# A change to a kernel

A Trainium2 kernel in raw Bass. Each change is traced through the code before it is run; then its result is given, and at the end why.

## The inputs

From the reference program:

~~~python
D_MODEL = 1024
BATCH = 1
SEQ = 256
DEPTH = 1
CHUNK = 64
MIX_WIDTH = D_MODEL
POOL_WIDTH = D_MODEL // 2
POOL_GROUPS = 4
POOL_GROUP_DIM = POOL_WIDTH // POOL_GROUPS
POOL_WINDOWS = (2, 4, 8, 16)
GDN_WIDTH = MIX_WIDTH - POOL_WIDTH
GDN_HEADS = 4
GDN_HEAD_DIM = GDN_WIDTH // GDN_HEADS
CONV_WIDTH = 4
D_FF = 4 * D_MODEL
EPS = 1e-6
IN_WIDTH = POOL_WIDTH + 4 * GDN_WIDTH + 2 * GDN_HEADS
DEPTH_2 = 2
N_MIXERS = 2
N_LAYERS_A = (DEPTH_2 + 1) // 2
N_LAYERS_B = DEPTH_2 // 2
SGU_BLOCK = 128
SGU_WIDTH = 2 * D_MODEL
SGU_GROUPS = 16
SGU_GROUP_DIM = SGU_WIDTH // SGU_GROUPS
RWKV_HEAD_DIM = 64
RWKV_HEADS = D_MODEL // RWKV_HEAD_DIM
DECAY_LORA = 64
AAA_LORA = 64
MV_LORA = 32
GATE_LORA = 128
FFN_HIDDEN = 4 * D_MODEL
RMS_EPS = 1e-6
LN_EPS = 1e-5
GN_EPS = 64e-5
_drawn_inputs = setup_inputs
def setup_inputs(seed=0):
    out = dict(first_inputs(seed))
    for name, value in second_inputs(seed + 1).items():
        if name != "x":
            out[name + "_2"] = value
    return out
def setup_inputs(seed=0):
    import zlib
    import numpy as np
    out = dict(_drawn_inputs(seed))
    spreads = {}
    factors = {'norm_mix': 2.822,
     'gdn_norm': 6.502,
     'norm_mlp': 3.088,
     'sgu_b_in_2': 4.931,
     'sgu_ln_g_2': 3.876,
     'sgu_ln_b_2': 8.0,
     'rwkv_w_lora_a_2': 8.0,
     'rwkv_w_lora_b_2': 8.0,
     'rwkv_a0_2': 5.141,
     'rwkv_ln_g_2': 5.074,
     'rwkv_ln_b_2': 8.0}
    for name, (base, spread) in spreads.items():
        noise = np.random.default_rng([zlib.crc32(name.encode()), seed]).standard_normal(out[name].shape)
        drawn = base * np.exp(spread * noise) if base else spread * noise
        out[name] = __import__('jax').numpy.asarray(drawn.astype(out[name].dtype))
    for name, factor in factors.items():
        out[name] = (out[name] * factor).astype(out[name].dtype)
    return out
~~~

## The kernel

This version passes the check below. Parts that the changes do not touch are left out, as marked.

~~~python
from contextlib import ExitStack
import concourse.bass as bass
import numpy as np
from concourse import mybir
F32 = mybir.dt.float32
F32R = mybir.dt.float32r
ALU = mybir.AluOpType
ACT = mybir.ActivationFunctionType
AX_X = mybir.AxisListType.X
P = 128
T = 256
D = 1024
# ... lines 13 to 18 left out
NPOOL, NGDN = 4, 4
# ... lines 20 to 25 left out
UNIT = 2048
# ... lines 27 to 45 left out
    ("rwkv_ln_b", 8), ("a_log", 4), ("dt_bias", 4),
]:
# ... lines 48 to 54 stand in the diff
    ("ident", P), ("upper", P), ("upper_strict", P), ("neg_upper_strict", P), ("lower_strict", P),
    ("levels", len(LEVELS) * P), ("cum", P + 1), ("heads", P), ("pool_head", 64), ("quads", P // 32),
]:
    CMATS[_name] = (_at, _n)
    _at += _n
NCM = _at
# ... lines 61 to 78 left out
class Chain:
    def __init__(self, engine, semaphore):
        self.engine, self.semaphore, self.n = engine, semaphore, 0
    def add(self, instruction):
        instruction.then_inc(self.semaphore, 1)
        self.n += 1
        return self.n
    def settle(self, n=None):
        self.engine.wait_ge(self.semaphore, self.n if n is None else n)
# ... lines 88 to 90 left out
def build_on(ctx, nc, dram, out, last_phase):
    def sb(name, shape, dtype=F32):
        return ctx.enter_context(nc.sbuf_tensor("sb_" + name, shape, dtype))
    def sem(name):
        return ctx.enter_context(nc.semaphore(name))
# ... lines 96 to 104 left out
    cm = sb("constants", [P, NCM])
# ... lines 106 to 114 left out
    over_hid = place("over_hidden", 2 * UNIT, [P, UNIT])
# ... lines 116 to 120 left out
    banks = ctx.enter_context(nc.psum_tensor("banks", [P, 4096], F32))
    bank = [banks[:, 512 * b:512 * b + 512] for b in range(8)]
    def carve(start, *shape):
        n = int(np.prod(shape))
        assert start + n <= ARENA, (start, n, ARENA)
        v = arena[:, start:start + n]
        if len(shape) == 2:
            v = v.rearrange("p (a b) -> p a b", b=shape[1])
        elif len(shape) == 3:
            v = v.rearrange("p (a b c) -> p a b c", b=shape[1], c=shape[2])
        return v
# ... lines 132 to 140 left out
    ident, ones = cmat("ident"), sb("ones", [P, P])[:, :]
    level_mask = lambda l: cmat("levels", LEVELS.index(l))
    f32 = lambda ap: ap.bitcast(F32)
    two = lambda ap: ap.rearrange("p (a b) -> p a b", a=2)
    def over(ap, n):
        return ap.rearrange("p (a b) -> p a b", a=1).broadcast_to([P, n, ap.shape[1]])
# ... lines 147 to 154 left out
    act_chain, dve_chain, pool_chain = sem("act_chain"), sem("dve_chain"), sem("pool_chain")
    vec_in, cm_in, ab_in, wpool_in = (sem(n) for n in (
        "vectors_in", "constants_in", "ab_weights_in", "pool_weights_in"))
# ... lines 158 to 166 stand in the diff
    A_WO, A_FFN3 = A_RWKV + 32, A_RWKV + 40
    sq_done = sem("squares")
    ss_done = sem("square_sums")
# ... lines 170 to 174 left out
    g_ready, gsum_ps, decay_done = sem("log_decays"), sem("decay_sums_in_psum"), sem("decays")
    decay_mask, at_done = sem("masked_decays"), sem("attention")
    conv_first, conv_done, silu_done = sem("first_tap"), sem("convolved"), sem("activated")
    box_sum = sem("trailing_sums")
    kqn_done, prod_ps = sem("keys_queries_normalised"), sem("products_in_psum")
    tr_ps, tr_done = sem("transposed_in_psum"), sem("transposed")
    pool_sum, pool_ps = sem("pooled"), sem("pool_mixed_in_psum")
    step_ps, step_sb = sem("step_in_psum"), sem("step_taken")
    z_done = sem("gate_z")
    lt_ready = sem("l_transposed")
    inv_lt, inv_x_ps, inv_x, inv_d_ps = (sem(n) for n in (
        "inv_level", "inv_x_psum", "inv_x", "inv_d_psum"))
    inv_wt, inv_t_ps, inv_w = sem("inv_wt"), sem("inv_t_psum"), sem("inv_w")
# ... lines 188 to 193 left out
    MX = Buffers()
    MX.pre, MX.pre_v = carve(0, 8, T + 3), carve(14424, 4, T + 3)
    MX.WT, MX.mix = carve(0, 8, P), carve(1040, 4, T)
    MX.pu = carve(2072, 4, T + 16)
    MX.qkv = carve(3160, 12, T)
    MX.z, MX.box = carve(6232, 4, T), carve(6232, 4, T)
    MX.ET, MX.R = carve(7256, 8, P), carve(7256, 8, P)
    MX.AT = carve(8280, 8, P)
    MX.LT, MX.GS = carve(9304, 8, P), carve(9304, 8, P)
# ... lines 203 to 209 stand in the diff
    MX.qg = sb("keys_by_token", [P, 4, P])
    MX.rB = carve(15460, T)
    MX.wpool = carve(15716, 4, P)
    MX.wab = carve(16228, KT, 8)
# ... lines 214 to 222 stand in the diff
    wab_hi, wab_lo = sb("ab_high", [P, KT, 8], F32R), sb("ab_low", [P, KT, 8], F32R)
    def by_k(w):
# ... lines 225 to 237 left out
    FB.sq = carve(2048, KT, T)
# ... lines 239 to 244 left out
    SG.sq = [carve(4096, KT, T), carve(6144, KT, T)]
    SG.ws = carve(8192, GT, P)
    SG.bv = carve(10240, SGU_E)
    SG.T = carve(12288, GT, P)
# ... lines 249 to 278 left out
    RW = Buffers()
    RW.H = carve(0, KT, T + 1)
    RW.V = carve(0, KT, T)
    RW.XS = carve(2056, KT, T)
    RW.XK = carve(10248, KT, T)
    RW.w0, RW.lb = over_hid[:, 0:D], over_hid[:, D:2 * D]
    RW.g_lb = carve(5128, D)
    RW.IP = carve(6152, KT, CH, P)
    RW.HW = carve(6152, T)
    RW.K = carve(8200, KT, T)
    RW.sq = carve(0, KT, T)
    RW.prev = [carve(4104 + T * i, T) for i in range(2)]
    RW.A = carve(10248, KT, T)
    RW.LD = carve(12296, CH, D)
    RW.R = carve(12296, KT, T)
    RW.PC = carve(14344, KT, CH, P + 1)
    RW.HG = carve(16408, T)
    RW.a = over_hid[:, :].rearrange("p (a b) -> p a b", b=T)
    RW.la_raw = arena[:, 12288:14336]
    RW.la_sc = [carve(4104 + 4096 * i, KT, 2 * P) for i in range(2)]
    RW.omm, RW.omka, RW.kk1k = carve(16664, 48), carve(16712, 8), carve(16720, 8)
    RW.pz, RW.stats, RW.mv, RW.rs = (carve(16728, 8), carve(16736, 8, 6), carve(16784, 8, 2), carve(16800, 8, 1))
    part = lambda o, n: over_act[:, o:o + n * P].rearrange("p (a b) -> p a b", b=P)
    second = lambda s, h: raw[s][:, 1024 * h:1024 * h + 1024].rearrange("p (a b) -> p a b", b=P)
    RW.W, RW.X, RW.L5, RW.L6 = part(0, 8), part(1024, 8), part(2048, 8), part(3072, 8)
    RW.AK, RW.RK = [second(0, 0), carve(6152, 8, P)], [second(0, 1), carve(7176, 8, P)]
    RW.RB, RW.WTs = [second(3, 0), carve(14344, 8, P)], [second(3, 1), second(1, 0)]
    RW.YN = [a.rearrange("p a b -> p (a b)")[:, 0:512].rearrange("p (a b) -> p a b", b=RN) for a in RW.RB]
    RW.RHS, RW.SA = carve(15368, 8, RN), carve(15880, 8, RN)
    RW.BON = raw[2][:, 0:512].rearrange("p (a b) -> p a b", b=T)
    RW.tok, RW.Z = MX.qg, sb("state", [P, 2, P])
    MX.part = RW.Z[:].rearrange("p a b -> p (a b)")
    NB, NM = 32, 32
    blocks = lambda v: v.rearrange("p (a b) -> p a b", b=NB)
    RW.DB, RW.LB, RW.WB = blocks(arena[:, 4104:5128]), blocks(arena[:, 6152:7176]), blocks(arena[:, 7176:8200])
    RW.WTB, RW.WWB = RW.DB, blocks(raw[2][:, 1024:2048])
    RW.rB = RW.Z[:].rearrange("p a b -> p (a b)")
    RW.KF, RW.part = RW.tok[:].rearrange("p a b -> p (a b)").rearrange("p (a b) -> p a b", b=T), RW.Z[:].rearrange("p a b -> p (a b)")
    RW.vtok = RW.XS.rearrange("p a b -> p (a b)").rearrange("p (m n) -> p m n", m=CH)
# ... lines 318 to 348 left out
    ps_at = lambda q, name: len(PE_TAIL) * q + PE_TAIL.index(name) + 1
    act_at = lambda q, name: len(ACT_TAIL) * q + ACT_TAIL.index(name) + 1
# ... lines 351 to 357 stand in the diff
        def load(u, s, srcs, i=None, i_step=0):
            if i is None:
# ... lines 360 to 363 left out
            for dst, src in srcs:
                sp.dma_start(dst, src).then_inc(landed[s], 16)
# ... lines 366 to 400 left out
        def load_sgu():
            sp.wait_ge(x_done, X_MIX + 4)
            for dst, src in ((SG.ws[:], dram["w_s_t"]), (SG.bv[:], every(dram["sgu_b_in_2"][0:1, SGU_E:])),
                             (SG.T[:].rearrange("p a b -> p (a b)"), every(dram["sgu_b_s_2"].rearrange("a g i -> a (g i)")))):
                sp.dma_start(dst, src).then_inc(sgu_in, 16)
# ... lines 406 to 411 left out
        for h in range(2):
            sp.dma_start(x[:, 4 * h:4 * h + 4, :],
                         dram["x_t"].rearrange("(k p) t -> p k t", p=P)[:, 4 * h:4 * h + 4, :]).then_inc(x_in[h], 16)
        for j, c in enumerate(IN_COLS):
# ... lines 416 to 421 left out
            if j == 2:
                sp.dma_start(cm[:], dram["constants"]).then_inc(cm_in, 16)
# ... lines 424 to 438 left out
        if on["rwkv"]:
            for q in range(3):
                for c in range(4):
                    inner(U_RKV + 4 * q + c, rkv_v[(1, 0, 2)[q]], c)
                    if (q, c) == (0, 3):
                        sp.wait_ge(w_used, U_LORA)
                        for dst, src in ((RW.lb[0:64, :], dram["rwkv_w_lora_b_2"][0]),
                                         (RW.w0, every(dram["rwkv_w0_2"][0:1, :])),
                                         (RW.lb[64:P, :], dram["rwkv_a_lora_b_2"][0])):
                            sp.dma_start(dst, src).then_inc(lora_in, 16)
# ... lines 449 to 463 left out
    def _(pool):
        chain = Chain(pool, pool_chain)
        pool.memset(MX.pre[:, :, 0:3], 0.0)
        pool.memset(MX.pre_v[:, :, 0:3], 0.0)
        pool.memset(MX.pu[:, :, 0:16], 0.0).then_inc(edges_set, 1)
        chain.add(pool.memset(MX.Wb, 0.0))
# ... lines 470 to 499 stand in the diff
            src = MX.pu[:, g, :]
            for d in range(g + 1):
                w = 1 << d
                lo = 2 * w - 1
                chain.settle()
                if d < g:
                    dst = MX.doubling[d % 2]
                    chain.add(pool.tensor_tensor(dst[:, lo:], src[:, lo:], src[:, lo - w:T + 16 - w], ALU.add))
                    src = dst
                else:
                    pool.tensor_tensor(MX.box[:, g, :], src[:, 16:], src[:, 16 - w:T + 16 - w], ALU.add)\
                        .then_inc(box_sum, 1)
                    pool.wait_ge(box_sum, g + 1)
# ... lines 513 to 528 left out
    def _(act):
        chain = Chain(act, act_chain)
        def high(u, i=None):
            s = u % RING
            if type(i) is int:
                u, i = u + 4 * i, None
            if i is None:
                act.wait_ge(landed[s], landed_value(u))
                if u >= RING:
                    act.wait_ge(w_used, u - RING + 1)
            else:
                act.wait_ge(landed[s], i * 16 + landed_value(u))
                act.wait_ge(w_used, i * 4 + (u - RING + 1))
            nc.scalar.activation(whi[s][:], raw[s][:], ACT.Copy).then_inc(hi_done, 1)
        def rsqrt_of_sums(dst, ps, n, eps=EPS):
# ... lines 544 to 554 left out
        for k in range(KT):
            act.wait_ge(x_in[k // 4], 16)
            nc.scalar.activation(act_hi[:, k, :], x[:, k, :], ACT.Copy, scale=vcol("norm_mix", k)).then_inc(a_hi, 1)
# ... lines 558 to 567 stand in the diff
        act.wait_ge(const_set, 1)
        rsqrt_of_sums(MX.rB, bank[7][:, 0:T], D).then_inc(r_done, 1)
        s = MX.s
        def first_tap(i):
            act.wait_ge(proj_out, CONV_UNITS[i] + 1)
            for t in (2 * i, 2 * i + 1):
                pre = MX.pre[:, t, :] if t < 8 else MX.pre_v[:, t - 8, :]
                nc.scalar.activation(MX.qkv[:, t, :], pre[:, 3:T + 3], ACT.Copy, scale=tap_weight(t, 0))\
                    .then_inc(conv_first, 1)
        def silu(i):
            act.wait_ge(conv_done, 2 * i + 2)
            kq = MX.qkv[:, 2 * i:2 * i + 2, :]
            nc.scalar.activation(kq, kq, ACT.Silu).then_inc(silu_done, 1)
            if i < 4:
                act.wait_ge(silu_done, i + 1)
                nc.scalar.activation(MX.sq[:, 2 * i:2 * i + 2, :], kq, ACT.Square).then_inc(sq_done, 1)
# ... lines 584 to 605 stand in the diff
        high(3)
        high(4)
        first_tap(1)
# ... lines 609 to 613 left out
        chain.add(nc.scalar.activation(s[5], s[1], ACT.Exp, scale=-1.0))
        chain.add(nc.scalar.activation(s[4][:, 0, :], vcol("a_log", 0, 4), ACT.Exp))
        chain.settle()
        chain.add(nc.scalar.activation(s[2], s[2], ACT.Exp, scale=-1.0))
        chain.settle()
# ... lines 619 to 621 left out
        act.wait_ge(log_g, 1)
        act.wait_ge(cm_in, 16)
        for m in range(CH):
            for h in range(4):
# ... lines 626 to 640 stand in the diff
            rows = slice(32 * b, 32 * b + 32)
# ... lines 642 to 670 stand in the diff
        scale_of(3)
        for m in range(CH):
            act.wait_ge(tr_ps, 2 + m)
            nc.scalar.activation(MX.Vt[:, 4 * m:4 * m + 4, :], bank[2 + m][:].rearrange("p (a b) -> p a b", a=4),
                                 ACT.Copy).then_inc(tr_done, 1)
        high(11)
        act.wait_ge(step_ps, 2)
        nc.scalar.activation(MX.S[:], bank[7][:].rearrange("p (a b) -> p a b", a=4), ACT.Copy).then_inc(step_sb, 1)
        high(12)
        for g in range(NPOOL):
# ... lines 681 to 683 left out
            nc.scalar.activation(act_hi[:, g, :], two(bank[2 + g // 2][:])[:, g % 2, :], ACT.Copy,
                                 scale=vcol("pool_scale", g)).then_inc(a_hi, 1)
# ... lines 686 to 688 left out
        for h in range(2):
            act.wait_ge(step_ps, 5 + h)
            nc.scalar.activation(MX.R[:].rearrange("p (a c) b -> p a (c b)", a=4)[:, 2 * h:2 * h + 2, :],
                                 two(bank[h][:]), ACT.Square).then_inc(sq_done, 1)
        high(13)
        for h in range(2):
            act.wait_ge(ss_done, 6 + h)
            rsqrt_of_sums(MX.rko[:, 2 * h:2 * h + 2, :], two(bank[6 + h][:]), P).then_inc(r_done, 1)
        for h in range(NGDN):
            act.wait_ge(step_sb, 5 + h)
            nc.scalar.activation(act_hi[:, 4 + h, :], MX.mix[:, h, :], ACT.Copy).then_inc(a_hi, 1)
# ... lines 700 to 702 left out
        def mlp(j):
            u0, xd, h0 = FFN_U[j], FFN_X[j], FFN_H[j]
            for k in range(KT):
# ... lines 706 to 713 left out
                nc.scalar.activation(act_hi[:, k, :], x[:, k, :], ACT.Copy, scale=vcol(FFN_G[j], k)).then_inc(a_hi, 1)
# ... lines 715 to 717 left out
            nc.scalar.activation(FB.sq[:], x[:], ACT.Square).then_inc(sq_done, 1)
# ... lines 719 to 812 left out
        if on["rwkv"]:
# ... lines 814 to 875 left out
            def diagonals(q):
                act.wait_ge(pair_ps, 2 * q + 2)
                b0 = (4, 6)[q % 2]
                src = banks[:, 512 * b0:512 * b0 + 1024].rearrange("p (a b) -> p a b", a=8)
# ... lines 880 to 941 left out
            def halves(dst, b, done, value, then, more=lambda h: None):
                for h in range(2):
                    act.wait_ge(done, value + h + 1)
                    more(h)
                    nc.scalar.activation(dst[:, 4 * h:4 * h + 4, :], bank[b + h][:].rearrange("p (a b) -> p a b", a=4),
                                         ACT.Copy).then_inc(then, 1)
            def take_x(q, l):
# ... lines 949 to 955 stand in the diff
                                                src[:, :, 8 * q:8 * q + 8].rearrange("p i n -> p n i"), ACT.Copy,
                                                scale=cm[:, CMATS["quads"][0] + b:CMATS["quads"][0] + b + 1])
                last.then_inc(done, 1)
            def spread_w(q):
                act.wait_ge(base_done, 1)
                if q:
                    act.wait_ge(inv_x_ps, XD + 4 * q)
# ... lines 963 to 972 left out
            def copied(p, name, dst, src):
                act.wait_ge(tail_ps, ps_at(p, name))
                nc.scalar.activation(dst, src, ACT.Copy).then_inc(tail_act, 1)
# ... lines 976 to 980 left out
            def copy_rhs0(q):
                act.wait_ge(rhs_ps, q + 1)
                nc.scalar.activation(RW.RHS[:, 0:4, :], four(bank[6][:, 0:T]), ACT.Copy).then_inc(rhs_done, 1)
# ... lines 984 to 986 left out
            def output_high(ks):
                for k in ks:
                    act.wait_ge(out_done, k // 2 + 1)
                    nc.scalar.activation(act_hi[:, k, :], RW.R[:, k, :], ACT.Copy).then_inc(a_hi, 1)
# ... lines 991 to 1017 left out
            act.wait_ge(inv_d_ps, XD + 16)
# ... lines 1019 to 1023 left out
        if on["end"]:
            mlp(2)
            for c in range(4):
                act.wait_ge(x_done, X_FFN3 + c + 1)
                nc.scalar.activation(FB.sq[:, 2 * c:2 * c + 2, :], x[:, 2 * c:2 * c + 2, :], ACT.Square).then_inc(sq_done, 1)
            act.wait_ge(ss_done, SS["final"] + 1)
            rsqrt_of_sums(FB.r2[2], bank[6][:, 0:T], D).then_inc(r_done, 1)
    @block.vector
    def _(dve):
        chain = Chain(dve, dve_chain)
        def low(u, i=None):
            s = u % RING
            dve.wait_ge(hi_done, u + 1 if i is None else i * 4 + (u + 1))
            nc.vector.tensor_tensor(wlo[s][:], raw[s][:], f32(whi[s][:]), ALU.subtract).then_inc(lo_done, 1)
# ... lines 1038 to 1046 left out
        for k in range(KT):
            dve.wait_ge(x_in[k // 4], 16)
            dve.wait_ge(a_hi, A_MIX + k + 1)
            nc.vector.scalar_tensor_tensor(act_lo[:, k, :], x[:, k, :], vcol("norm_mix", k), f32(act_hi[:, k, :]),
                                           ALU.mult, ALU.subtract).then_inc(a_lo, 1)
        def low_half(j, t):
            dve.wait_ge(hi_done if t else hi_half, j + 1)
            nc.vector.tensor_tensor(half_of(wlo[j], t), half_of(raw[j], t), half_of(f32(whi[j][:]), t), ALU.subtract)\
                .then_inc(lo_done if t else lo_half, 1)
        low_half(0, 0)
# ... lines 1057 to 1063 stand in the diff
            j = CONV_UNITS[i]
            dve.wait_ge(w_used, U_IN + j + 1)
            pre = MX.pre[:, 2 * i:2 * i + 2, :] if i < 4 else MX.pre_v[:, 2 * i - 8:2 * i - 6, :]
            nc.vector.tensor_tensor(pre[:, :, 3:T + 3], two(bank[j % 2][:]), rB2, ALU.mult).then_inc(proj_out, 1)
        def taps(i):
            dve.wait_ge(proj_out, CONV_UNITS[i] + 1)
            for tap in range(1, CONV):
                for t in (2 * i, 2 * i + 1):
# ... lines 1072 to 1080 left out
                    else:
                        ins.then_inc(conv_done, 1)
        def take_pool(j):
            dve.wait_ge(w_used, U_IN + j + 1)
            nc.vector.tensor_tensor(MX.pu[:, 2 * (j - 4):2 * (j - 4) + 2, 16:T + 16], two(bank[j % 2][:]), rB2,
                                    ALU.mult).then_inc(proj_out, 1)
        def take_z(j):
# ... lines 1088 to 1103 stand in the diff
        taps(0)
        dve.wait_ge(ab_ps, 1)
        nc.vector.tensor_tensor(MX.ab_t, bank[6][0:8, 0:T], MX.rB[0:8, :], ALU.mult).then_inc(ab_col, 1)
        low(2)
        take_pre(1)
# ... lines 1109 to 1126 left out
        last.then_inc(log_g, 1)
        def normalise(i):
            dve.wait_ge(r_done, 2 + i)
            kq, by = MX.qkv[:, 2 * i:2 * i + 2, :], MX.sq[:, 2 * i:2 * i + 2, :]
            if i < 2:
                nc.vector.tensor_tensor(kq, kq, by, ALU.mult).then_inc(kqn_done, 1)
            else:
                nc.vector.scalar_tensor_tensor(kq, kq, float(P) ** -0.5, by, ALU.mult, ALU.mult).then_inc(kqn_done, 1)
# ... lines 1135 to 1139 left out
        for m in range(CH):
            dve.wait_ge(decay_done, m + 1)
# ... lines 1142 to 1144 left out
        for m in range(CH):
# ... lines 1146 to 1151 left out
            last.then_inc(lt_ready, 1)
        low(6)
        take_pre(3)
        dve.wait_ge(mx_diag, 1)
        chain.add(nc.vector.transpose(MX.B, MX.D))
        chain.settle()
        for j in range(15):
            if j == 8:
                take_pool(4)
            shape = [P, 2, 15 - j, j + 1]
            tmp = MX.part[:, 0:2 * shape[2] * shape[3]].rearrange("p (s a b) -> p s a b", s=2, b=j + 1)
            below = MX.W16[:, :, j + 1:16, 0:j + 1]
            chain.add(nc.vector.tensor_tensor(tmp, MX.B16[:, :, j + 1:16, j:j + 1].broadcast_to(shape),
                                              MX.W16[:, :, j:j + 1, 0:j + 1].broadcast_to(shape), ALU.mult))
# ... lines 1166 to 1201 stand in the diff
        for h in range(4):
            nc.vector.tensor_scalar(MX.Kd[:, h, :], bank[7][:, h * P:h * P + P], s[8][:, 1, h:h + 1], None, ALU.mult)
        nc.vector.tensor_scalar(s[10][:, 0, :], s[8][:, 0, :], -1.0, None, ALU.mult).then_inc(kqn_done, 1)
        dve.wait_ge(step_ps, 1)
        for h in range(4):
# ... lines 1207 to 1212 stand in the diff
        for m in range(CH):
            dve.wait_ge(prod_ps, 3 + m)
# ... lines 1215 to 1228 left out
        for g in range(NPOOL):
            dve.wait_ge(a_hi, A_OUT + 2 * (g // 2) + 2)
            nc.vector.scalar_tensor_tensor(act_lo[:, g, :], two(bank[2 + g // 2][:])[:, g % 2, :], vcol("pool_scale", g),
                                           f32(act_hi[:, g, :]), ALU.mult, ALU.subtract).then_inc(a_lo, 1)
        low(12)
        low(13)
        dve.wait_ge(sq_done, 7)
        dve.wait_ge(z_done, 3)
        for h in range(4):
# ... lines 1238 to 1241 left out
            nc.vector.tensor_tensor(MX.mix[:, h, :], MX.mix[:, h, :], MX.z[:, h, :], ALU.mult).then_inc(step_sb, 1)
# ... lines 1243 to 1246 left out
        def mlp_low(j, c):
            for k in (2 * c, 2 * c + 1):
                dve.wait_ge(x_done, FFN_X[j] + c + 1)
                dve.wait_ge(a_hi, FFN_A[j] + k + 1)
                nc.vector.scalar_tensor_tensor(act_lo[:, k, :], x[:, k, :], vcol(FFN_G[j], k), f32(act_hi[:, k, :]),
                                               ALU.mult, ALU.subtract).then_inc(a_lo, 1)
# ... lines 1253 to 1270 left out
        def gating_low(c):
            for k in (2 * c, 2 * c + 1):
                dve.wait_ge(x_done, X_FFN1 + c + 1)
                dve.wait_ge(a_hi, A_SGU + k + 1)
                nc.vector.scalar_tensor_tensor(act_lo[:, k, :], x[:, k, :], SG.g[:, k:k + 1], f32(act_hi[:, k, :]),
                                               ALU.mult, ALU.subtract).then_inc(a_lo, 1)
# ... lines 1277 to 1286 left out
        def mlp(j, after_sum=lambda c: None):
# ... lines 1288 to 1294 left out
            def hidden(i, then=lambda s: None):
                for s in range(2):
                    hs = slice(2 * s, 2 * s + 2)
                    dve.wait_ge(relu_done, i * 2 + (16 * j + s + 1))
                    nc.vector.tensor_tensor(FB.h[:, hs, :], FB.r[:, hs, :], FB.r[:, hs, :], ALU.mult).then_inc(r_sq, 1)
                for s in range(2):
                    hs = slice(2 * s, 2 * s + 2)
# ... lines 1302 to 1476 left out
        if on["rwkv"]:
# ... lines 1478 to 1481 left out
            def mix(q, k, xs):
# ... lines 1483 to 1615 left out
            def take_l(q):
                for l, dst in ((5, RW.L5), (6, RW.L6)):
                    for h in range(2):
                        dve.wait_ge(pair_ps, 8 + 2 * q + h + 1)
                        if q:
                            dve.wait_ge(inv_x_ps, XD + 4 * (q - 1) + 2 * (l - 5) + 2)
                        nc.vector.tensor_tensor(dst[:, 4 * h:4 * h + 4, :], four(bank[6 + h][:]),
                                                over(level_mask(l), 4), ALU.mult).then_inc(l_masked, 1)
            def add_level(q, l):
                WT = RW.WTs[q % 2]
                for h in range(2):
# ... lines 1627 to 1633 stand in the diff
                for t in range(2):
# ... lines 1635 to 1725 left out
    def _(pe):
# ... lines 1727 to 1766 left out
        def sum_squares(sq, n, dst):
            for k in range(n):
                last = nc.tensor.matmul(dst, ones, sq[:, k, :], start=k == 0, stop=k == n - 1)
            return last
        pe.wait_ge(const_set, 1)
        pe.wait_ge(sq_done, 1)
# ... lines 1773 to 1776 left out
        def part(j, n):
# ... lines 1778 to 1784 stand in the diff
                cs = slice(t * P, t * P + P)
# ... lines 1786 to 1801 stand in the diff
                               start=k == 0, stop=k == KT - 1)
        ins.then_inc(ab_ps, 1)
        first(1)
        pe.wait_ge(cm_in, 16)
        pe.wait_ge(ab_col, 3)
        for m in range(CH):
            ins = nc.tensor.matmul(bank[6][:, T + 8 * m:T + 8 * m + 8], MX.ab_t[:, m * P:m * P + P], ident[0:8, 0:8],
                                   start=True, stop=True)
        ins.then_inc(rtok_ps, 1)
        def norms(i):
            pe.wait_ge(sq_done, 2 + i)
# ... lines 1813 to 1815 left out
            last.then_inc(ss_done, 1)
# ... lines 1817 to 1826 left out
        part(3, 0)
        part(3, 1)
        pe.wait_ge(kqn_done, 2)
        products(0, 2)
        pe.wait_ge(g_ready, 1)
        pe.wait_ge(r_done, 3)
        for m in range(CH):
            for h in range(4):
# ... lines 1835 to 1841 stand in the diff
        nc.tensor.matmul(bank[6][:, 24:28], cmat("lower_strict"), MX.s[7][:, 0, :], start=True, stop=True)\
            .then_inc(gsum_ps, 1)
        part(3, 2)
        part(3, 3)
        take(4)
        pe.wait_ge(decay_done, 3)
        for h in range(4):
# ... lines 1849 to 1907 stand in the diff
            last.then_inc(tr_ps, 1)
        part(9, 0)
        hp = lambda h: slice(h * P, h * P + P)
        pe.wait_ge(decay_done, 4)
        pe.wait_ge(tr_done, 2)
        for h in range(4):
            last = nc.tensor.matmul(bank[6][:, hp(h)], MX.WT[:, h, :], MX.Vt[:, h, :], start=True, stop=True)
        last.then_inc(step_ps, 1)
        part(9, 1)
        pe.wait_ge(kqn_done, 5)
# ... lines 1918 to 1929 left out
        for g in range(NPOOL):
            pe.wait_ge(pool_sum, g + 1)
# ... lines 1932 to 2101 left out
        if on["rwkv"]:
# ... lines 2103 to 2246 left out
            def right_products(q, l):
                WT = RW.WTs[q % 2]
# ... lines 2249 to 2305 left out
            def second_solution(p):
                WT = RW.WTs[p % 2]
# ... lines 2308 to 2330 left out
            def outputs_by_channel(p):
# ... lines 2332 to 2338 left out
                for t in range(2):
                    for m in range(CH):
                        o = t * T + m * P
                        src = RW.YN[p % 2][:, 4 * m + 2 * t:4 * m + 2 * t + 2, :].rearrange("p a b -> p (a b)")
# ... lines 2343 to 2457 left out
~~~

## The check

Each version is built for the chip and then run in the instruction-level simulator with its race detector on. The run must end, and the outputs must be finite and agree with the reference within bounds. A version can fail by a data race, a semaphore race, a deadlock, NaN or inf, wrong values, a read of memory that it has not written, or a refusal by the build. The simulator fills memory that was never written with NaN and refuses most reads of bytes that still belong to an earlier tile.

## Change 1, to the kernel above

~~~diff
--- before.py
+++ after.py
@@ -48,7 +48,7 @@
     VECS[_name] = (_at, _n)
     _at += _n
 NV = _at
-LEVELS = (4, 5, 6)
+LEVELS = (5, 6)
 CMATS = {}
 _at = 0
 for _name, _n in [
@@ -158,9 +158,10 @@
     x_in = [sem(f"x_in{h}") for h in range(2)]
     half_landed = [sem(f"half_landed{j}") for j in range(2)]
     hi_half, lo_half = sem("half_high"), sem("half_low")
-    log_g, go_ready = sem("log_decays_by_token"), sem("decay_totals")
+    log_g = sem("log_decays_by_token")
     const_set, edges_set, blocks_set = sem("constants_set"), sem("edges_set"), sem("blocks_set")
     mx_diag, mx_base, mx_wide = sem("mixer_diagonals"), sem("mixer_base_inverted"), sem("mixer_wt_spread")
+    mx_l4, mx_w6, x_squared = sem("mixer_l_below"), sem("mixer_w_upper"), sem("x_squared")
     a_hi = sem("activation_high")
     a_lo = sem("activation_low")
     A_MIX, A_OUT, A_FFN1, A_SGU, A_FFN2, A_RWKV = 0, 8, 16, 24, 32, 40
@@ -203,7 +204,9 @@
     MX.sq = carve(10328, KT, T)
     MX.rko = carve(11352, 4, T)
     MX.Vt = carve(12376, 8, P)
-    MX.L = [carve(10328, 8, P), carve(12376, 8, P), MX.LT]
+    by_32 = lambda o: carve(o, 8, 32)
+    MX.L4, MX.X4, MX.X5 = by_32(10328), by_32(10584), by_32(10840)
+    MX.W6, MX.X6 = carve(12376, 8, 64), carve(12888, 8, 64)
     MX.vn, MX.GO = carve(13400, 8, P), carve(13400, 4, P)
     MX.doubling = [carve(13400 + (T + 16) * i, T + 16) for i in range(2)]
     MX.Kd, MX.S = carve(14424, 4, P), carve(14936, 4, P)
@@ -214,9 +217,9 @@
     MX.s = [carve(16308 + 8 * i, CH, 4) for i in range(12)]
     MX.ab_t = carve(16404, T)[0:8, :]
     MX.B, MX.Wb = over_hid[:, 0:1024], arena[:, 12376:13400]
-    MX.D, MX.E = over_hid[:, 1024:2048], over_hid[:, 1024:2048]
-    MX.W, MX.X = (over_hid[:, 1024 * i:1024 * i + 1024].rearrange("p (a b) -> p a b", b=P) for i in range(2))
+    MX.D = over_hid[:, 1024:2048]
     in_blocks = lambda v: v.rearrange("p (a b) -> p a b", b=32)
+    MX.Wc, MX.E = in_blocks(over_hid[:, 0:1024]), in_blocks(over_hid[:, 1024:2048])
     halves_of = lambda v: v.rearrange("p (s r) -> p s r", s=2)[:, :, 0:512].rearrange("p s (a b) -> p s a b", b=32)
     MX.B16, MX.W16 = halves_of(over_hid[:, 0:1056]), halves_of(arena[:, 12376:13432])
     epst = sb("epsilons", [P, 6])
@@ -351,7 +354,7 @@
     sb_at = lambda q, name: len(SB_TAIL) * q + SB_TAIL.index(name) + 1
     rec_at = lambda q, name, m: 6 * q + 2 * ["AK", "RK", "RB"].index(name) + m + 1
     TAIL = lambda p: (bank[4], bank[5]) if p < 3 else (bank[6], bank[7])
-    XD, WTD, WD = 6, 6, 6
+    XD, WTD, WD = 3, 3, 2
     block = ctx.enter_context(nc.Block())
     @block.sync
     def _(sp):
@@ -470,30 +473,12 @@
         pool.memset(MX.D, 0.0).then_inc(blocks_set, 1)
         chain.settle()
         pool.memset(MX.Wb[:, ::33], 1.0).then_inc(blocks_set, 1)
-        for h in range(2):
-            hs = slice(4 * h, 4 * h + 4)
-            pool.wait_ge(x_in[h], 16)
-            chain.add(pool.tensor_tensor(MX.sq[:, hs, :], x[:, hs, :], x[:, hs, :], ALU.mult))
-        for n in (4, 2):
-            chain.settle()
-            chain.add(pool.tensor_tensor(MX.sq[:, 0:n, :], MX.sq[:, 0:n, :], MX.sq[:, n:2 * n, :], ALU.add))
-        chain.settle()
-        pool.tensor_tensor(MX.sq[:, 0, :], MX.sq[:, 0, :], MX.sq[:, 1, :], ALU.add).then_inc(sq_done, 1)
-        pool.wait_ge(log_g, 1)
-        for h in range(4):
-            last = pool.tensor_scalar(MX.GO[:, h, :], ones, MX.s[7][:, 1, h:h + 1], None, ALU.mult)
-        last.then_inc(go_ready, 1)
+        pool.wait_ge(kqn_done, 2)
+        pool.memset(MX.L4[:], 0.0).then_inc(blocks_set, 1)
         pool.wait_ge(cm_in, 16)
         pool.wait_ge(decay_done, 2)
+        pool.wait_ge(conv_done, 12)
         pool.tensor_tensor(MX.AT[:], MX.ET[:], over(cmat("upper"), 8), ALU.mult).then_inc(decay_mask, 1)
-        pool.wait_ge(lt_ready, 2)
-        pool.wait_ge(kqn_done, 2)
-        pool.tensor_tensor(MX.L[0][:], MX.LT[:], over(level_mask(4), 8), ALU.mult).then_inc(inv_lt, 1)
-        pool.wait_ge(mx_base, 1)
-        pool.tensor_tensor(MX.L[1][:], MX.LT[:], over(level_mask(5), 8), ALU.mult).then_inc(inv_lt, 1)
-        pool.wait_ge(mx_diag, 1)
-        pool.wait_ge(inv_lt, 2)
-        pool.tensor_tensor(MX.L[2][:], MX.LT[:], over(level_mask(6), 8), ALU.mult).then_inc(inv_lt, 1)
         pool.wait_ge(proj_out, 6)
         pool.wait_ge(gsum_ps, 3)
         for g in range(NPOOL):
@@ -558,10 +543,15 @@
         def high_half(j, t):
             act.wait_ge(landed[j] if t else half_landed[j], 16)
             nc.scalar.activation(half_of(whi[j], t), half_of(raw[j], t), ACT.Copy).then_inc(hi_done if t else hi_half, 1)
+        def x_squares(h):
+            hs = slice(4 * h, 4 * h + 4)
+            nc.scalar.activation(MX.sq[:, hs, :], x[:, hs, :], ACT.Square).then_inc(x_squared, 1)
         high_half(0, 0)
+        x_squares(0)
         high_half(0, 1)
         act.wait_ge(ab_in, 16)
         nc.scalar.activation(wab_hi[:], MX.wab[:], ACT.Copy).then_inc(ab_col, 1)
+        x_squares(1)
         high_half(1, 0)
         high_half(1, 1)
         act.wait_ge(ss_done, 1)
@@ -584,22 +574,10 @@
         def scale_of(i):
             act.wait_ge(ss_done, 2 + i)
             rsqrt_of_sums(MX.sq[:, 2 * i:2 * i + 2, :], two(bank[4 + i % 2][:]), 1.0).then_inc(r_done, 1)
-        def take_w(l):
-            for h in range(2):
-                act.wait_ge(inv_t_ps, 2 * l + h + 1)
-                if l:
-                    act.wait_ge(inv_x_ps, 2 * (l - 1) + h + 1)
-                nc.scalar.activation(MX.W[:, 4 * h:4 * h + 4, :], bank[2 + h][:].rearrange("p (a b) -> p a b", a=4),
-                                     ACT.Copy).then_inc(inv_w, 1)
-        def take_x(l):
-            for h in range(2):
-                act.wait_ge(inv_x_ps, 2 * l + h + 1)
-                if l:
-                    act.wait_ge(inv_d_ps, 2 * (l - 1) + h + 1)
-                else:
-                    act.wait_ge(mx_wide, 1)
-                nc.scalar.activation(MX.X[:, 4 * h:4 * h + 4, :], bank[2 + h][:].rearrange("p (a b) -> p a b", a=4),
-                                     ACT.Copy).then_inc(inv_x, 1)
+        eight = lambda ap: ap.rearrange("p (a b) -> p a b", a=8)
+        def take_x(n, dst, src):
+            act.wait_ge(inv_x_ps, n)
+            nc.scalar.activation(dst, eight(src), ACT.Copy).then_inc(inv_x, 1)
         high(2)
         first_tap(0)
         silu(0)
@@ -626,15 +604,18 @@
                 last = nc.scalar.activation(MX.GS[:, 4 * m + h, :], cmat("lower_strict"), ACT.Copy,
                                             scale=s[7][:, m, h:h + 1])
         last.then_inc(g_ready, 1)
+        for h in range(4):
+            last = nc.scalar.activation(MX.GO[:, h, :], ones, ACT.Copy, scale=s[7][:, 1, h:h + 1])
+        last.then_inc(g_ready, 1)
         first_tap(2)
         for m in range(CH):
             act.wait_ge(gsum_ps, m + 1)
             nc.scalar.activation(MX.ET[:, 4 * m:4 * m + 4, :], bank[4 + m][:].rearrange("p (a b) -> p a b", a=4),
                                  ACT.Exp).then_inc(decay_done, 1)
+        high(6)
         act.wait_ge(gsum_ps, 3)
         nc.scalar.activation(MX.qg[:], bank[7][:].rearrange("p (a b) -> p a b", a=4), ACT.Exp).then_inc(decay_done, 1)
         nc.scalar.activation(s[8].rearrange("p a b -> p (a b)"), bank[6][:, 20:28], ACT.Exp).then_inc(decay_done, 1)
-        high(6)
         act.wait_ge(blocks_set, 2)
         act.wait_ge(lt_ready, 2)
         for b in range(4):
@@ -642,29 +623,40 @@
             last = nc.scalar.activation(in_blocks(MX.D)[rows, :, 0:8].rearrange("p i n -> p n i"),
                                         MX.LT[rows, :, 32 * b:32 * b + 32], ACT.Copy)
         last.then_inc(mx_diag, 1)
+        act.wait_ge(blocks_set, 3)
+        for b in range(0, P, 32):
+            last = nc.scalar.activation(MX.L4[b:b + 16, :, 16:32], MX.LT[b:b + 16, :, b + 16:b + 32], ACT.Copy)
+        last.then_inc(mx_l4, 1)
         first_tap(3)
         high(7)
         high(8)
-        high(9)
-        act.wait_ge(mx_base, 1)
+        act.wait_ge(kqn_done, 2)
+        take_x(1, MX.X4[:], bank[2][:, 0:T])
+        act.wait_ge(inv_w, 1)
+        act.wait_ge(mx_base, 3)
+        for b in (0, 32):
+            last = nc.scalar.activation(MX.W6[b:b + 32, :, b:b + 32],
+                                        MX.Wc[b:b + 32, :, 0:8].rearrange("p c n -> p n c"), ACT.Copy)
+        last.then_inc(mx_w6, 1)
+        take_x(2, MX.X5[:], bank[2][:, T:2 * T])
+        act.wait_ge(inv_wt, 1)
+        act.wait_ge(conv_done, 4)
         act.wait_ge(cm_in, 16)
         for b in range(4):
             last = nc.scalar.activation(MX.WT[:, :, 32 * b:32 * b + 32],
-                                        in_blocks(MX.E)[:, :, 0:8].rearrange("p i n -> p n i"), ACT.Copy,
+                                        MX.E[:, :, 0:8].rearrange("p i n -> p n i"), ACT.Copy,
                                         scale=cm[:, CMATS["quads"][0] + b:CMATS["quads"][0] + b + 1])
         last.then_inc(mx_wide, 1)
-        take_w(0)
+        act.wait_ge(inv_d_ps, 2)
+        nc.scalar.activation(MX.W6[32:64, :, 0:32], eight(bank[5][32:64, T:2 * T]), ACT.Copy).then_inc(inv_w, 1)
+        first_tap(4)
+        take_x(3, MX.X6[64:P, :, :], bank[3][64:P, :])
         silu(2)
-        take_x(0)
+        high(9)
         silu(3)
         high(10)
-        take_w(1)
-        first_tap(4)
-        take_x(1)
         silu(4)
-        take_w(2)
         first_tap(5)
-        take_x(2)
         silu(5)
         log_exp()
         scale_of(2)
@@ -949,7 +941,7 @@
                 n = XD + 4 * q + 2 * l
                 halves(RW.X, 0, inv_x_ps, n, inv_x, lambda h: act.wait_ge(inv_d_ps, n + h - 1))
             def take_w(q):
-                halves(RW.W, 0, inv_t_ps, WD + 2 * q, inv_w)
+                halves(RW.W, 0, inv_t_ps, 2 * q, inv_w)
             def spread(dst, src, q, done):
                 for b in range(4):
                     last = nc.scalar.activation(dst[:, :, 32 * b:32 * b + 32],
@@ -1057,7 +1049,11 @@
         low_half(0, 1)
         dve.wait_ge(ab_col, 1)
         nc.vector.tensor_tensor(wab_lo[:], MX.wab[:], f32(wab_hi[:]), ALU.subtract).then_inc(ab_col, 1)
+        dve.wait_ge(x_squared, 2)
+        chain.add(nc.vector.tensor_tensor(MX.sq[:, 0:4, :], MX.sq[:, 0:4, :], MX.sq[:, 4:8, :], ALU.add))
         low_half(1, 0)
+        chain.settle()
+        nc.vector.tensor_tensor(MX.sq[:, 0:2, :], MX.sq[:, 0:2, :], MX.sq[:, 2:4, :], ALU.add).then_inc(sq_done, 1)
         low_half(1, 1)
         rB2 = over(MX.rB, 2)
         def take_pre(i):
@@ -1088,16 +1084,21 @@
             dve.wait_ge(w_used, U_IN + j + 1)
             nc.vector.tensor_tensor(MX.z[:, 2 * (j - 8):2 * (j - 8) + 2, :], two(bank[j % 2][:]), rB2, ALU.mult)\
                 .then_inc(z_done, 1)
-        def add_level(l):
-            for h in range(2):
-                hs = slice(4 * h, 4 * h + 4)
-                dve.wait_ge(inv_d_ps, 2 * l + h + 1)
-                if l:
-                    dve.wait_ge(inv_wt, 2 * (l - 1) + h + 1)
-                else:
-                    dve.wait_ge(mx_wide, 1)
-                nc.vector.tensor_tensor(MX.WT[:, hs, :], MX.WT[:, hs, :],
-                                        bank[4 + h][:].rearrange("p (a b) -> p a b", a=4), ALU.add).then_inc(inv_wt, 1)
+        eight = lambda ap: ap.rearrange("p (a b) -> p a b", a=8)
+        def add_first_level():
+            dve.wait_ge(inv_d_ps, 1)
+            for dst, o in ((MX.Wc[:, 0:16, 0:8], P), (MX.E[:, 16:32, 0:8], 0)):
+                by = eight(bank[4][:, o:o + P]).rearrange("p n j -> p j n")
+                nc.vector.tensor_tensor(dst, dst, by, ALU.add).then_inc(inv_wt if o == 0 else inv_w, 1)
+        def add_second_level():
+            dve.wait_ge(inv_d_ps, 2)
+            dve.wait_ge(mx_wide, 1)
+            for b in (0, 64):
+                ins = nc.vector.tensor_copy(MX.WT[b:b + 32, :, b + 32:b + 64], eight(bank[5][b:b + 32, 0:T]))
+            ins.then_inc(inv_wt, 1)
+        def add_third_level():
+            dve.wait_ge(inv_d_ps, 3)
+            nc.vector.tensor_copy(MX.WT[0:64, :, 64:P], eight(bank[4][0:64, :])).then_inc(inv_wt, 1)
         dve.wait_ge(r_done, 1)
         dve.wait_ge(edges_set, 1)
         take_pre(0)
@@ -1166,36 +1167,39 @@
             chain.settle()
             chain.add(nc.vector.tensor_tensor(below, below, tmp, ALU.add))
             chain.settle()
-        nc.vector.transpose(MX.E, MX.Wb).then_inc(mx_base, 1)
+        nc.vector.transpose(MX.Wc, in_blocks(MX.Wb).rearrange("p i c -> p c i")).then_inc(mx_base, 1)
+        nc.vector.transpose(MX.E, in_blocks(MX.Wb)).then_inc(mx_base, 1)
+        dve.wait_ge(mx_base, 2)
+        nc.vector.memset(MX.W6[0:32, :, 32:64], 0.0).then_inc(mx_base, 1)
+        take_pool(5)
         low(7)
-        take_pool(5)
+        add_first_level()
         taps(2)
+        add_second_level()
+        take_pre(4)
         taps(3)
-        add_level(0)
-        take_pre(4)
         low(8)
-        dve.wait_ge(conv_done, 8)
-        for g in range(NPOOL):
-            dve.wait_ge(box_sum, g + 1)
-            src, fr = MX.box[:, g, :], MX.pu[:, g, 16:T + 16]
-            ph = CMATS["pool_head"][0] + 16 * g
-            chain.add(nc.vector.scalar_tensor_tensor(MX.mix[:, g, 16:T], src[:, 16:T], 1.0 / (2 << g), fr[:, 16:T],
-                                                     ALU.mult, ALU.subtract))
-            chain.add(nc.vector.tensor_tensor(MX.mix[:, g, 0:16], src[:, 0:16], cm[:, ph:ph + 16], ALU.mult))
-        for g in range(NPOOL):
-            chain.settle(chain.n - 2 * (NPOOL - 1 - g))
-            nc.vector.tensor_tensor(MX.mix[:, g, 0:16], MX.mix[:, g, 0:16], MX.pu[:, g, 16:32], ALU.subtract)\
-                .then_inc(pool_sum, 1)
-        low(9)
-        add_level(1)
+        add_third_level()
         taps(4)
         take_pre(5)
         taps(5)
-        add_level(2)
+        low(9)
         low(10)
         normalise(2)
         normalise(3)
-        take_z(8)
+        def pool_differences():
+            dve.wait_ge(conv_done, 8)
+            for g in range(NPOOL):
+                dve.wait_ge(box_sum, g + 1)
+                src, fr = MX.box[:, g, :], MX.pu[:, g, 16:T + 16]
+                ph = CMATS["pool_head"][0] + 16 * g
+                chain.add(nc.vector.scalar_tensor_tensor(MX.mix[:, g, 16:T], src[:, 16:T], 1.0 / (2 << g), fr[:, 16:T],
+                                                         ALU.mult, ALU.subtract))
+                chain.add(nc.vector.tensor_tensor(MX.mix[:, g, 0:16], src[:, 0:16], cm[:, ph:ph + 16], ALU.mult))
+            for g in range(NPOOL):
+                chain.settle(chain.n - 2 * (NPOOL - 1 - g))
+                nc.vector.tensor_tensor(MX.mix[:, g, 0:16], MX.mix[:, g, 0:16], MX.pu[:, g, 16:32], ALU.subtract)\
+                    .then_inc(pool_sum, 1)
         dve.wait_ge(tr_ps, 1)
         dve.wait_ge(decay_done, 4)
         dve.wait_ge(conv_done, 12)
@@ -1207,6 +1211,9 @@
             last = nc.vector.tensor_scalar(MX.vn[:, h, :], bank[6][:, h * P:h * P + P], s[5][:, 0, h:h + 1], None,
                                            ALU.mult)
         last.then_inc(step_sb, 1)
+        pool_differences()
+        dve.wait_ge(pool_sum, 4)
+        take_z(8)
         dve.wait_ge(kqn_done, 4)
         nc.vector.tensor_tensor(MX.qg[:], MX.qkv[:, 4:8, P:T], MX.qg[:], ALU.mult).then_inc(at_done, 1)
         dve.wait_ge(decay_mask, 1)
@@ -1627,7 +1634,7 @@
                     hs = slice(4 * h, 4 * h + 4)
                     dve.wait_ge(inv_d_ps, XD + 4 * q + 2 * l + h + 1)
                     if l:
-                        dve.wait_ge(inv_t_ps, WD + 2 * q + h + 1)
+                        dve.wait_ge(inv_t_ps, 2 * q + h + 1)
                     nc.vector.tensor_tensor(WT[:, hs, :], WT[:, hs, :], four(bank[2 + h][:]), ALU.add).then_inc(inv_wt, 1)
             def take_state(p):
                 dve.wait_ge(tail_ps, ps_at(p, "Z"))
@@ -1778,7 +1785,7 @@
             if n == 0:
                 pe.wait_ge(proj_out, j - 1)
             quarter(U_IN + j, j % 2, n)
-        def first(j, between=None):
+        def first(j):
             h, l = (w[j][:, :].rearrange("p (k n) -> p k n", k=KT) for w in (whi, wlo))
             for t in range(2):
                 pe.wait_ge(lo_done if t else lo_half, j + 1)
@@ -1786,16 +1793,15 @@
                 for k in range(KT):
                     if j == 0 and t == 0:
                         pe.wait_ge(a_lo, A_MIX + k + 1)
-                    if between and t == 1 and k == 4:
-                        between()
                     ins = split_matmul(bank[j][:, t * T:t * T + T], h[:, k, cs], l[:, k, cs], act_hi[:, k, :],
                                        act_lo[:, k, :], start=k == 0, stop=k == KT - 1)
             ins.then_inc(w_used, 1)
         def input_squares():
             pe.wait_ge(const_set, 1)
             pe.wait_ge(sq_done, 1)
-            nc.tensor.matmul(bank[7][:, 0:T], ones, MX.sq[:, 0, :], start=True, stop=True).then_inc(ss_done, 1)
-        first(0, input_squares)
+            sum_squares(MX.sq, 2, bank[7][:, 0:T]).then_inc(ss_done, 1)
+        first(0)
+        input_squares()
         pe.wait_ge(ab_col, 2)
         for k in range(KT):
             ins = split_matmul(bank[6][0:8, 0:T], wab_hi[:, k, :], wab_lo[:, k, :], act_hi[:, k, :], act_lo[:, k, :],
@@ -1835,7 +1841,7 @@
                 last = nc.tensor.matmul(bank[4 + m][:, h * P:h * P + P], MX.GS[:, 4 * m + h, :], cmat("upper"),
                                         start=True, stop=True)
             last.then_inc(gsum_ps, 1)
-        pe.wait_ge(go_ready, 1)
+        pe.wait_ge(g_ready, 2)
         for h in range(4):
             nc.tensor.matmul(bank[7][:, h * P:h * P + P], MX.GO[:, h, :], cmat("upper"), start=True, stop=True)
         nc.tensor.matmul(bank[6][:, 20:24], cmat("upper"), MX.s[7][:, 1, :], start=True, stop=True)
@@ -1849,59 +1855,81 @@
             last = nc.tensor.transpose(bank[7][:, h * P:h * P + P], MX.qkv[:, h, 0:P], ident)
         last.then_inc(tr_ps, 1)
         take(5)
-        def turn_wt(l):
-            for h in range(2):
-                if l == 0:
-                    pe.wait_ge(mx_wide, 1)
-                else:
-                    pe.wait_ge(inv_wt, 2 * (l - 1) + h + 1)
-                    pe.wait_ge(inv_x, 2 * (l - 1) + h + 1)
-                for q in range(4):
-                    last = nc.tensor.transpose(bank[2 + h][:, q * P:q * P + P], MX.WT[:, 4 * h + q, :], ident)
-                last.then_inc(inv_t_ps, 1)
-        def left_level(l):
-            pe.wait_ge(inv_lt, l + 1)
-            for h in range(2):
-                pe.wait_ge(inv_w, 2 * l + h + 1)
-                for q in range(4):
-                    last = nc.tensor.matmul(bank[2 + h][:, q * P:q * P + P], MX.L[l][:, 4 * h + q, :],
-                                            MX.W[:, 4 * h + q, :], start=True, stop=True)
-                last.then_inc(inv_x_ps, 1)
-        def right_level(l):
-            if l == 0:
-                pe.wait_ge(decay_done, 2)
-            for h in range(2):
-                pe.wait_ge(inv_x, 2 * l + h + 1)
-                for q in range(4):
-                    last = nc.tensor.matmul(bank[4 + h][:, q * P:q * P + P], MX.X[:, 4 * h + q, :],
-                                            MX.WT[:, 4 * h + q, :], start=True, stop=True)
-                last.then_inc(inv_d_ps, 1)
+        quads = [slice(b, b + 32) for b in range(0, P, 32)]
+        def left_first():
+            pe.wait_ge(mx_l4, 1)
+            pe.wait_ge(mx_base, 1)
+            for g in range(8):
+                for b in quads:
+                    ins = nc.tensor.matmul(bank[2][b, 32 * g:32 * g + 32], MX.L4[b, g, :], MX.Wc[b, :, g], start=True,
+                                           stop=True)
+            ins.then_inc(inv_x_ps, 1)
+        def right_first():
+            pe.wait_ge(mx_base, 2)
+            pe.wait_ge(inv_x, 1)
+            pe.wait_ge(decay_done, 2)
+            for g in range(8):
+                for b in quads:
+                    nc.tensor.matmul(bank[4][b, 16 * g:16 * g + 16], MX.X4[b, g, :], MX.E[b, 16:32, g], start=True,
+                                     stop=True)
+                    ins = nc.tensor.matmul(bank[4][b, P + 16 * g:P + 16 * g + 16], MX.E[b, :, g], MX.X4[b, g, 0:16],
+                                           start=True, stop=True)
+            ins.then_inc(inv_d_ps, 1)
+        def left_second():
+            pe.wait_ge(inv_w, 1)
+            pe.wait_ge(inv_x, 1)
+            for g in range(8):
+                for b in (0, 64):
+                    ins = nc.tensor.matmul(bank[2][b + 32:b + 64, T + 32 * g:T + 32 * g + 32],
+                                           MX.LT[b:b + 32, g, b + 32:b + 64], MX.Wc[b:b + 32, :, g], start=True, stop=True)
+            ins.then_inc(inv_x_ps, 1)
+        def right_second():
+            pe.wait_ge(inv_x, 2)
+            pe.wait_ge(inv_wt, 1)
+            for g in range(8):
+                for b in (0, 64):
+                    nc.tensor.matmul(bank[5][b:b + 32, 32 * g:32 * g + 32], MX.X5[b + 32:b + 64, g, :],
+                                     MX.E[b + 32:b + 64, :, g], start=True, stop=True)
+                ins = nc.tensor.matmul(bank[5][32:64, T + 32 * g:T + 32 * g + 32], MX.E[32:64, :, g],
+                                       MX.X5[32:64, g, :], start=True, stop=True)
+            ins.then_inc(inv_d_ps, 1)
+        def left_third():
+            pe.wait_ge(mx_w6, 1)
+            pe.wait_ge(inv_w, 2)
+            for g in range(8):
+                ins = nc.tensor.matmul(bank[3][64:P, 64 * g:64 * g + 64], MX.LT[0:64, g, 64:P], MX.W6[0:64, g, :],
+                                       start=True, stop=True)
+            ins.then_inc(inv_x_ps, 1)
+        def right_third():
+            pe.wait_ge(inv_x, 3)
+            pe.wait_ge(inv_wt, 2)
+            for g in range(8):
+                ins = nc.tensor.matmul(bank[4][0:64, 64 * g:64 * g + 64], MX.X6[64:P, g, :], MX.WT[64:P, g, 64:P],
+                                       start=True, stop=True)
+            ins.then_inc(inv_d_ps, 1)
         part(6, 0)
         part(6, 1)
+        left_first()
         part(6, 2)
-        turn_wt(0)
+        right_first()
         part(6, 3)
-        left_level(0)
+        left_second()
         part(7, 0)
-        right_level(0)
+        right_second()
         part(7, 1)
-        turn_wt(1)
+        left_third()
         part(7, 2)
-        left_level(1)
+        right_third()
         part(7, 3)
-        right_level(1)
         part(8, 0)
-        turn_wt(2)
         part(8, 1)
-        left_level(2)
-        part(8, 2)
-        right_level(2)
-        part(8, 3)
-        pe.wait_ge(inv_wt, 6)
+        pe.wait_ge(inv_wt, 3)
         norms(2)
         norms(3)
+        part(8, 2)
+        part(8, 3)
         pe.wait_ge(silu_done, 6)
-        pe.wait_ge(inv_x, 6)
+        pe.wait_ge(inv_x, 3)
         for m in range(CH):
             for h in range(4):
                 last = nc.tensor.transpose(bank[2 + m][:, h * P:h * P + P], MX.qkv[:, 8 + h, m * P:m * P + P], ident)
~~~

### Trace

**Step 1. The hunks in order.**
- `LEVELS` loses 4, so `cm` narrows by 128 columns.
- `go_ready` goes; `mx_l4`, `mx_w6`, `x_squared` come.
- `MX.L` becomes `L4` 10328–10584, `X4` to 10840, `X5` to 11096, `W6` 12376–12888, `X6` to 13400.
- `MX.W` and `MX.X` go; `Wc` lies on `B`, `E` on `D`.
- `XD, WTD, WD` become 3, 3, 2.
- Pool loses the squares, `GO` and level masks, gains the `L4` memset, and waits for `conv_done` 12 before `AT`.
- ACT gains the squares, `GO`, the `L4` copies and block copies; the `take_w`/`take_x` chain shrinks.
- The RWKV `inv_t_ps` counts lose `WD`.
- DVE sums squares, has three new level functions, and moves `pool_differences()` and `take_z(8)` after the `MX.vn` write.
- PE replaces three full levels by 32- and 64-wide block products on banks 2 to 5.

**Step 2. Input squares.** ACT writes `MX.sq` in two halves, `x_squared` 1 and 2. DVE waits for 2, adds rows 4–7 into 0–3 through the chain, settles, adds 2–3 into 0–1 and gives `sq_done` 1. PE sums two rows. Can PE's early `pe.wait_ge(sq_done, 1)` deadlock? Besides loads and DVE's own chain, the DVE instructions before it need `a_hi`, `hi_half`, `hi_done`, `ab_col` and `x_squared`, all from ACT, which at that point waits only on loads. No cycle appears.

**Step 3. `GO`.** ACT has waited for `log_g` 1 before `GS`, so `s[7]` is ready. `g_ready` reaches 2 after `GO`, and PE waits for 2 before the bank 7 products. Pool's later scratch use of 13400 waits for `gsum_ps` 3, which PE posts after those products. Ordered.

**Step 4. Small block buffers.** `L4`, `X4`, `X5` cover `sq` rows 0, 1 and 2. Those rows' last readers are `normalise(0)` and `normalise(1)`, giving `kqn_done` 2. Pool waits for it before the memset, ACT before `take_x(1)`. Rows 4–7 start at 11352, above 11096. `W6` lies on `Wb`: the memset waits for `mx_base` 2, after both transposes, and ACT's copies wait for 3. `X6` is written after `inv_x_ps` 3, later still.

**Step 5. Algebra of the levels.** `Wc[i, c, n]` holds W and `E[c, i, n]` its transpose per 32-block. `left_first` gives X4 = L·W on rows 16–31. `right_first` gives the increments of `E[:, 16:32]` and `Wc[:, 0:16]`. `left_second` fills bank 2 columns 256–511 in quadrants 1 and 3 only, and `take_x(2)` reads all four. Does that leak? `X5` is later read only at partitions 32–63 and 96–127, so the other rows never enter a product. Whether those PSUM bytes were written earlier depends on `products(0, 2)`, whose body is left out. The third level uses `W6`: two diagonal blocks, a zero block, and the block from bank 5, complete at `inv_w` 2.

**Step 6. PSUM.** In bank 2, `left_second` waits for `inv_x` 1, after ACT's read. In bank 4, `right_third` waits for `inv_wt` 2, after DVE's first-level read, and `norms(2)` waits for `inv_wt` 3. In bank 5, DVE reads quadrants 0 and 2 while ACT may read quadrant 1; the Trainium skill's PSUM page measures different quadrants of one bank as clean. Row tiles of one product group write distinct quadrants.

**Step 7. Counts and progress.** `inv_x_ps`, `inv_x`, `inv_d_ps` and `inv_wt` each end the mixer at 3, `inv_w` at 2, `inv_t_ps` at 0: the constants match. Progress: `take_x(1)`, `add_first_level`, `left_second`, `take_x(2)`, `mx_wide`, `right_second`, `add_second_level`, `left_third`, `take_x(3)`, `right_third`, `add_third_level` each wait on something earlier. `first_tap(4)` needs `take_pre(4)`, which follows `add_second_level`; `taps(5)` needs `first_tap(5)`, after `silu(4)`, which needs `taps(4)`. Pool's wait for `conv_done` 12 is met by `taps(5)`, which needs nothing from Pool after that point. No deadlock is found.

**Step 8. The moved pool block.** Pool's window sums use `MX.doubling = [carve(13400 + (T + 16) * i, T + 16) ...]`, columns 13400–13944. DVE's `MX.vn = carve(13400, 8, P)` receives `MX.vn[:, h, :]` for h = 0 to 3, columns 13400–13912. Both cover the same partitions. What orders them?

In the old order DVE ran `dve.wait_ge(box_sum, g + 1)` for g up to 3 long before `vn`. `box_sum` 4 follows Pool's last read of the scratch, so that wait also protected `vn`. Now the sequence is `normalise(3)`, waits `tr_ps` 1, `decay_done` 4, `conv_done` 12, the `Kd` writes, `dve.wait_ge(step_ps, 1)`, the `vn` writes, and only then `pool_differences()`.

**Step 9. Indirect order?** `step_ps` 1 comes from PE after `decay_done` 4 and `tr_done` 2. `tr_done` comes from ACT copies waiting on `tr_ps` 2 and 3, whose PE transposes need `silu_done` 6 and `inv_x` 3. None of these printed waits is met by Pool after its `AT` multiply. `decay_mask` is waited for on DVE only after the `vn` block, and in any case precedes the doublings. `log_exp` and the body of `norms` are partly left out; nothing printed there names `box_sum`.

Pool meanwhile starts later than before. After `conv_done` 12 it multiplies 1024 elements per partition for `AT`, then for g = 1, 2, 3 writes one, two and three doublings, each settled. DVE's condition for `vn` also starts from `conv_done` 12. So `vn` may be written while Pool still writes or reads 13400–13944; the Trainium skill's architecture page calls unsynced concurrent access to the same memory a real hazard, since the engines are independent. The suspicion stands: both write/write and write/read pairs are unordered.

**Step 10. The rest of the move.** `box` shares `z` at 6232. `take_z(8)` follows `dve.wait_ge(pool_sum, 4)`, after all box reads. `MX.WT` lies on `pre` tiles 0–3; `conv_done` 4 covers `taps(1)`. Both hold.

**Step 11. Weighing.** One fault stands: the `vn` writes lost the `box_sum` wait that kept them behind Pool's scratch. The missing order does not depend on the schedule, so the race detector should report it before any wrong value reaches an output. The forecast is a data race in SBUF columns 13400–13912 between Pool's doublings and DVE's `vn`.

Verdict before the run: it fails with a data race (chance of passing: 9 in 100).

### Result

The version failed with a data race.

~~~text
RaceCondition: Single-core race (core 0)
WRITE(sb_arena) without proper synchronization with prior op READ(sb_arena) which is Pool instruction #16, but this WRITE is only synchronized with Pool instructions through #11.
Prior Instruction I-394 :  PL TensorTensor wait:S[pool_chain]>=2 out=[dt.float32@sb_arena_set+6488:[[16896, 128], [1, 256]]] in=[dt.float32@sb_arena_set+13416:[[16896, 128], [1, 256]], dt.float32@sb_arena_set+13414:[[16896, 128], [1, 256]]] op=AluOpType.add  update:S[trailing_sums]++1
Current Instruction I-2153 : DVE TensorScalarPtr wait:S[step_in_psum]>=1 out=[dt.float32@sb_arena_set+13400:[[16896, 128], [1, 128]]] in=[dt.float32@banks_set+3072:[[4096, 128], [1, 128]], dt.float32@sb_arena_set+16348:[[16896, 128], [1, 1]]] op0=AluOpType.mult reverse0=False op1=AluOpType.bypass reverse1=False apply_transpose=False is_tensor_scalar_addr=False is_scalar_tensor_tensor=False is_tensor_tensor_scan=False negate_second_output=False 
~~~

## Trying a fix

Steps 8 and 9 found this fault. Pool #16 is the `g = 1` box sum, output 6232 + 256 = 6488, reading the scratch from 13414. DVE's first `MX.vn` write starts at 13400, ordered only through Pool #11. The write needs `box_sum` 4; waiting there keeps `pool_differences()` moved.

~~~diff
--- before.py
+++ after.py
@@ -1208,4 +1208,5 @@
         nc.vector.tensor_scalar(s[10][:, 0, :], s[8][:, 0, :], -1.0, None, ALU.mult).then_inc(kqn_done, 1)
         dve.wait_ge(step_ps, 1)
+        dve.wait_ge(box_sum, NPOOL)
         for h in range(4):
             last = nc.vector.tensor_scalar(MX.vn[:, h, :], bank[6][:, h * P:h * P + P], s[5][:, 0, h:h + 1], None,
~~~

`box_sum` 4 comes after every doubling and every read of the scratch, so all four `vn` writes are ordered. The printed Pool path to it needs `conv_done` 12, `proj_out` 6 and `gsum_ps` 3, all met before DVE waits, so no cycle is seen. No count or address changes. The remaining risk is a later fault in the moved pool block, `take_z(8)` or the RWKV counts, some of whose users are left out. Chance of passing: 84 in 100.

The patched version passed the check.

The run confirms that the wait for `box_sum` 4 before the `vn` writes is enough for the check, though the patched version was not run on a chip. It cures the fault and leaves `pool_differences()` and `take_z(8)` where the change put them. It gives up the overlap of the `vn` writes with Pool's window sums. The waits for `g + 1` inside `pool_differences()` are now redundant, and no run tested it without them.

## Why change 1 failed

Where two engines access the same bytes and at least one of them writes, a chain of waits must order the two accesses, and the message shows that it was missing here. Before the change, DVE's waits for `box_sum` stood ahead of the `vn` writes in program order, so they guarded the scratch as well as `MX.box`. No printed wait on the path to `step_ps` replaces them.

A chip could be harmed too: `vn` could overwrite sums in progress, or Pool could overwrite `vn`.

The trace in hindsight. The forecast was right. Steps 8 and 9 decided it, and they hold. The message names another Pool access than the doublings of step 11: the `g = 1` box sum's read of the scratch against the h = 0 `vn` write, which step 9's "write/read" already covers. Step 9 relied on partly left-out bodies of `log_exp` and `norms`; the message shows that no ordering of that read hid there. Step 5's doubt about earlier bank 2 writes rests on the left-out `products` body; the patched version passed with those lines unchanged.

To carry over. When a block holding a cross-engine wait is moved later, list every later access that the wait had protected by program order, reads as well as writes, including accesses to buffers that the block itself never names, and check that something else still orders each one that now comes before the wait.
